# A change to a kernel

A Trainium2 kernel in raw Bass. Each change is traced through the code before it is run; then its result is given, and at the end why.

## The inputs

From the reference program:

~~~python
D_MODEL = 1024
BATCH = 1
SEQ = 256
DEPTH = 2
N_A = DEPTH // 2
N_B = DEPTH - N_A
CONV_W = 3
HEAD_DIM = 64
N_HEADS = D_MODEL // HEAD_DIM
N_KV_HEADS = 4
GROUP = N_HEADS // N_KV_HEADS
WINDOW = 128
BLOCK = 128
ROT_DIM = HEAD_DIM // 4
ROPE_THETA = 500000.0
D_FF = ((8 * D_MODEL // 3 + 255) // 256) * 256
EPS = 1e-6
NEG = -1e30
DEPTH_2 = 1
MLA_HEADS = 8
Q_LORA_RANK = 256
KV_LORA_RANK = 128
QK_NOPE_DIM = 64
QK_ROPE_DIM = 32
V_HEAD_DIM = 64
MLA_SCALE = (QK_NOPE_DIM + QK_ROPE_DIM) ** -0.5
Q_BLOCK = 128
RET_HEADS = 8
RET_HEAD_DIM = 64
RET_CHUNK = 128
D_MIX = MLA_HEADS * V_HEAD_DIM + RET_HEADS * RET_HEAD_DIM
D_FF_2 = 2816
ROPE_THETA_2 = 10000.0
IN_SIZES = (Q_LORA_RANK, KV_LORA_RANK, QK_ROPE_DIM,
            RET_HEADS * RET_HEAD_DIM, RET_HEADS * RET_HEAD_DIM,
            RET_HEADS * RET_HEAD_DIM, RET_HEADS * RET_HEAD_DIM)
D_IN = sum(IN_SIZES)
SPLIT_POINTS = tuple(int(s) for s in np.cumsum(IN_SIZES)[:-1])
_drawn_inputs = setup_inputs
def setup_inputs(seed=0):
    out = dict(first_inputs(seed))
    for name, value in second_inputs(seed + 1).items():
        if name != "x":
            out[name + "_2"] = value
    return out
def setup_inputs(seed=0):
    import zlib
    import numpy as np
    out = dict(_drawn_inputs(seed))
    spreads = {}
    factors = {'b_sinks': 4.022,
     'ffn1_norm_2': 8.0,
     'mix_norm_2': 7.213,
     'q_norm_2': 8.0,
     'kv_norm_2': 8.0,
     'ffn2_norm_2': 23.341}
    for name, (base, spread) in spreads.items():
        noise = np.random.default_rng([zlib.crc32(name.encode()), seed]).standard_normal(out[name].shape)
        drawn = base * np.exp(spread * noise) if base else spread * noise
        out[name] = __import__('jax').numpy.asarray(drawn.astype(out[name].dtype))
    for name, factor in factors.items():
        out[name] = (out[name] * factor).astype(out[name].dtype)
    return out
~~~

## The kernel

This version passes the check below. Parts that the changes do not touch are left out, as marked.

~~~python
import math
from contextlib import ExitStack
import numpy as np
import concourse.bass as bass
from concourse import mybir
F32 = mybir.dt.float32
F32R = mybir.dt.float32r
BF16 = mybir.dt.bfloat16
I32 = mybir.dt.int32
ALU = mybir.AluOpType
ACT = mybir.ActivationFunctionType
AX = mybir.AxisListType
P = 128
D = 1024
KT = D // P
SEQ = 256
# ... lines 17 to 21 left out
MLA_HEADS, NOPE, PE_DIM, QK = 8, 64, 32, 96
Q_RANK, KV_RANK = 256, 128
LATENT = Q_RANK + KV_RANK + PE_DIM
RET_HEADS, RHALF = 8, 32
MLA_SCALE = QK ** -0.5
# ... lines 27 to 54 left out
B_INDEX, C_INDEX, LAST = 2, 5, 7
# ... lines 56 to 104 left out
    for half in range(2):
# ... lines 106 to 463 left out
def walk_latent(step, freed):
# ... lines 465 to 478 left out
    step("squares", 1, C_INDEX)
    refill(step, freed, 2)
    projects(0, 0)
    step("gain", 1, C_INDEX, 0)
    step("rest", 1, C_INDEX, 0)
    step("gain", 1, C_INDEX, 1)
    step("rest", 1, C_INDEX, 1)
# ... lines 486 to 613 left out
    step("tail", 0, C_INDEX)
    walk_join(step, 0, C_INDEX)
# ... lines 616 to 618 left out
    walk_prep(step, 0, C_INDEX + 1)
    for kt in range(6, 8):
        output(1, kt)
    step("tail", 1, C_INDEX)
    walk_join(step, 1, C_INDEX)
# ... lines 624 to 642 left out
def build(nc, x_in, opening_in, stream, consts_in, table_in, pos_in, posts_in, out):
    with ExitStack() as ctx:
        def sem(name):
            return ctx.enter_context(nc.semaphore(name))
        def rows2(name):
            return [sem(f"{name}{t}") for t in range(2)]
        at = [(nc.sbuf_base + 63) // 64 * 64]
        def place(name, shape, dt, offset=None):
            size = int(np.prod(shape[1:])) * (2 if dt == BF16 else 4)
            if offset is None:
                offset = at[0]
                at[0] += (size + 63) // 64 * 64
            assert offset + size <= nc.sbuf_usable_end, (name, offset + size)
            return nc.alloc_sbuf_tensor_at(name, shape, dt, offset=offset)
# ... lines 657 to 670 left out
        pos_i = place("pos_i", [P, 2], I32)
        trig = place("trig", [P, 8, 64], F32)
        decay_t = place("decay_t", [P, 8, 16], F32)
        mx = [place(f"mx{t}", [P, 16], F32) for t in range(2)]
        negm = [place(f"negm{t}", [P, 16], F32) for t in range(2)]
        lsum = [place(f"lsum{t}", [P, 16], F32) for t in range(2)]
        lrec = [place(f"lrec{t}", [P, 16], F32) for t in range(2)]
        gn = [place(f"gn{i}", [P, 4, 8], F32) for i in range(2)]
        nsink = place("nsink", [P, 16], F32)
        at[0] += (w_high_at - at[0]) % 512
        actT_at = at[0]
        aTh = [place(f"aTh{t}", [P, 2, P], F32R) for t in range(2)]
        aTl = [place(f"aTl{t}", [P, 2, P], F32R) for t in range(2)]
        latTh = place("latTh", [P, 3, P], F32R, actT_at)
        latTl = place("latTl", [P, 3, P], F32R, actT_at + 3 * P * 4)
        union = at[0]
        hg = [place(f"hg{t}", [P, D], F32) for t in range(2)]
        gate = [place(f"gate{t}", [P, 256], F32) for t in range(2)]
        act = [place(f"act{t}", [P, 256], F32) for t in range(2)]
        aB = [place(f"aB{t}", [P, 256], F32) for t in range(2)]
        aF = [place(f"aF{t}", [P, 256], F32) for t in range(2)]
        cv = [place(f"cv{i}", [P, SEQ + 2], F32) for i in range(3)]
        yT = [place(f"yT{t}", [P, P], F32) for t in range(2)]
        first_w = place("first_w", [P, FIRST * CHUNK], F32)
        warm = place("warm", [P, 512], BF16)
        early = place("early", [P, EARLY * CHUNK], F32)
        at[0] = union
        qT = [place(f"qT{t}", [P, PAIRS, P], F32) for t in range(2)]
        qkv = [place(f"qkv{t}", [P, 1536], F32) for t in range(2)]
        kT = place("kT", [P, 2, SEQ], F32)
        x2h = [place(f"x2h{t}", [P, KT, P], F32R) for t in range(2)]
        x2l = [place(f"x2l{t}", [P, KT, P], F32R) for t in range(2)]
        sm = [place(f"sm{i}", [P, 4 * P + 4], F32) for i in range(2)]
        pr = [place(f"pr{i}", [P, 4 * P + 4], F32) for i in range(2)]
        prT = [place(f"prT{i}", [P, 4 * P], F32) for i in range(2)]
        xF = [place(f"xF{t}", [P, D], F32, union + 38 * 1024 + 4 * D * t) for t in range(2)]
        end_aTh = place("end_aTh", [P, 2, P], F32R, union + 34 * 1024)
# ... lines 708 to 719 stand in the diff
        mq_at = at[0]
        mq = place("mq", [P, MLA_HEADS, QK], F32)
        mk = place("mk", [P, MLA_HEADS, QK], F32)
        mv_at = at[0]
        mv = [place(f"mv{t}", [P, 512], F32) for t in range(2)]
        sq = [place(f"sq{i}", [P, 512], F32, mv_at + 2048 * i) for i in range(2)]
        roS = place("roS", [P, 4, SEQ], F32, lat_at)
        rqk_both = place("rqk", [P, 2, 1024], F32)
        rqk = [rqk_both[:, t, :] for t in range(2)]
        rv = [place(f"rv{t}", [P, 512], F32) for t in range(2)]
        p_at = at[0]
        mp = [place(f"mp{i}", [P, 2, SEQ], F32) for i in range(2)]
        latf = place("latf", [P, 3, P], F32, p_at)
        mpT_at = at[0]
        mpT = [place(f"mpT{i}", [P, 4 * P], F32) for i in range(2)]
        sd = [place(f"sd{i}", [P, 2, 2, SEQ], F32, p_at + i * 4096) for i in range(2)]
        yo = [place(f"yo{t}", [P, 512], F32, p_at + 2048 * t) for t in range(2)]
        ttmp = [place(f"ttmp{i}", [P, 2, 8, 16], F32, (p_at + 2048, p_at + 3072, mpT_at + 2048, mpT_at + 3072)[i]) for i in range(4)]
        late_ttmp = [place(f"late_ttmp{i}", [P, 2, 8, 16], F32, lat_at + 1024 * i) for i in range(4)]
        dm_at = [mq_at + 1536 * i for i in range(4)] + [mkT_at + 1536 * i for i in range(4)]
        dm = [place(f"dm{i}", [P, 3 * P], F32, dm_at[i]) for i in range(8)]
        dtmp = [place(f"dtmp{i}", [P, P], F32) for i in range(2)]
        ident = consts[:, C_ID:C_ID + P]
        feats = consts[:, C_FEATS:C_ROPE]
        rope1 = consts[:, C_ROPE:C_ROPE + 32].rearrange("p (t c f) -> p t c f", t=2, c=2)
        mask = consts[:, C_MASK:C_MASK + SEQ]
        inv_freq = consts[:, C_INV:C_INV + 32]
        rel = consts[:, C_REL:C_HALF]
        half_mean = consts[:, C_HALF:CONSTS]
        ss = [stat[:, 50 + 2 * t:52 + 2 * t] for t in range(2)]
        ms = [stat[:, 2 + t:3 + t] for t in range(2)]
        rr = [stat[:, 4 + t:5 + t] for t in range(2)]
        pss = [stat[:, 54 + 2 * t:56 + 2 * t] for t in range(2)]
        ss_end = stat[:, 58:59]
        pms = [stat[:, 8 + t:9 + t] for t in range(2)]
        prr = [stat[:, 10 + t:11 + t] for t in range(2)]
        lss = [stat[:, 12 + 2 * t:14 + 2 * t] for t in range(2)]
# ... lines 757 to 761 left out
        ang, kang, tang, cang, cosT, sinT = (trig[:, i, :] for i in range(6))
        cos2 = cosT.rearrange("p (t f) -> p t f", t=2)
        sin2 = sinT.rearrange("p (t f) -> p t f", t=2)
        lg_r2, lg_ax, lg_e, lg_s, lg_z, lg_p, lg = (decay_t[:, i, :] for i in range(7))
        pD = [ctx.enter_context(nc.psum_tensor(f"pD{t}", [P, D], F32)) for t in range(2)]
        pG = [ctx.enter_context(nc.psum_tensor(f"pG{t}", [P, 512], F32)) for t in range(2)]
        pT = [ctx.enter_context(nc.psum_tensor(f"pT{t}", [P, 512], F32)) for t in range(2)]
        w_loaded = [sem(f"w_loaded{i}") for i in range(RAW)]
        early_loaded = [sem(f"early_loaded{i}") for i in range(EARLY)]
        w_high_done = sem("w_high_done")
        w_split = sem("w_split")
        w_freed = sem("w_freed")
        first_loaded = [sem(f"first_loaded{i}") for i in range(len(STAGES))]
        first_done1, warm_ready = sem("first_done1"), sem("warm_ready")
        half_low = sem("half_low")
        h_loaded = rows2("h_loaded")
        xt_loaded, x_gained = [sem(f"xt_loaded{i}") for i in range(len(STAGES))], sem("x_gained")
        ident_loaded, tables_loaded = sem("ident_loaded"), sem("tables_loaded")
        post_loaded = sem("post_loaded")
        out_by_act, out_by_dve, out_stored = sem("out_by_act"), sem("out_by_dve"), sem("out_stored")
        out_by_pool, end_w1 = sem("out_by_pool"), sem("end_w1")
        d_quarter, end_m, end_weights = sem("d_quarter"), sem("end_m"), sem("end_weights")
        h_ready, ss_ready, r_ready = (rows2(n) for n in ("h_ready", "ss_ready", "r_ready"))
        pss_ready, pr_ready = (rows2(n) for n in ("pss_ready", "pr_ready"))
        hT_psum, hg_ready, xh_ready, xT_left, xT_right = (rows2(n) for n in ("hT_psum", "hg_ready", "xh_ready", "xT_left", "xT_right"))
        g_done0, d_done0 = sem("g_done0"), sem("d_done0")
        d_half = rows2("d_half")
        gate_ready, act_ready, actT_psum = (rows2(n) for n in ("gate_ready", "act_ready", "actT_psum"))
        cuT_ready, conv_done, ah_ready, aT_ready = (rows2(n) for n in ("cuT_ready", "conv_done", "ah_ready", "aT_ready"))
        halo_and_logs = sem("halo_and_logs")
        aB_ready, aF_moved = rows2("aB_ready"), rows2("aF_moved")
        hB_ready, hF_moved, hF_sent = sem("hB_ready"), rows2("hF_moved"), rows2("hF_sent")
        proj_done0 = sem("proj_done0")
        qkv_ready, rope_done, qkT_psum = rows2("qkv_ready"), sem("rope_done"), rows2("qkT_psum")
        kqT_act, kqT_dve = sem("kqT_act"), rows2("kqT_dve")
        s_done, sm_ready, p_ready, pn_ready = sem("s_done"), sem("sm_ready"), sem("p_ready"), sem("pn_ready")
        sink_set = sem("sink_set")
        pT_psum, pT_ready, pv_done = sem("pT_psum"), sem("pT_ready"), sem("pv_done")
# ... lines 800 to 807 stand in the diff
        rrope_done = rows2("rrope_done")
        rB_ready, rT_moved, rT_sent = sem("rB_ready"), sem("rT_moved"), sem("rT_sent")
        dm_exp, dm_ready = sem("dm_exp"), sem("dm_ready")
        rs_psum, sd_ready, rpv_done = sem("rs_psum"), sem("sd_ready"), sem("rpv_done")
        rgate, silu_ready = sem("rgate"), sem("silu_ready")
        gn_var, gn_r, gs_ready = sem("gn_var"), sem("gn_r"), sem("gs_ready")
        sq_ready, var_psum, ros_ready, yo_ready = sem("sq_ready"), sem("var_psum"), sem("ros_ready"), sem("yo_ready")
        catT_psum, cath_ready, catT_ready = sem("catT_psum"), rows2("cath_ready"), rows2("catT_ready")
        angles_ready, sincos_ready = sem("angles_ready"), sem("sincos_ready")
        pool_chain, ve_chain = sem("pool_chain"), sem("ve_chain")
        e_ready = sem("e_ready")
        def slot(c):
            return c % RING * CHUNK
        def split_count(c, shift=0):
            return c + 1 + shift * RING
        def split_done(eng, c, shift=0):
            eng.wait_ge(w_split, split_count(c, shift))
        def raw_of(c):
            if RAW <= c < RAW + EARLY:
                return early[:, (c - RAW) * CHUNK:(c - RAW + 1) * CHUNK]
            return raw[:, c % RAW * CHUNK:(c % RAW + 1) * CHUNK]
        def x_number(p, second=0):
            return p + second + (1 if p > B_INDEX else 0)
        def x_made(eng, t, number, halves=(0, 1)):
            for half in halves:
                eng.wait_ge((xT_left, xT_right)[half][t], number + 1)
        def freed_by(ph, b, out_part):
            return ph.d_chunk(b) + ph.kd if out_part else ph.g_chunk(b) + ph.cg
        def beside(ph, t, b):
            return ph in (FFN2, FFN3, FFN4) and t == 0 and b == 1
        def turned_in_product(ph, t, b):
            return ph in ((FFN2, FFN3, FFN4) if t == 0 else (FFN1, FFN2, FFN3)) and turned_by_pe(ph, t, b)
        def turned_h(t, p, half):
            if t == 1 and p == FFN3.index:
                return pD[1][:, 512 * half:512 * half + 512]
            return (pG, pT)[half][t][:]
        def act_parts(ph, t, b):
# ... lines 845 to 878 left out
        def unit(x, n, p, extra):
            count, keys = heads_of(n)[3:]
            wide = P * keys + 1
            return x[p][:, 0:count * wide].rearrange("p (x k) -> p x k", x=count)[:, :, 0:wide - 1 + extra]
# ... lines 883 to 975 left out
        def _(pool):
# ... lines 977 to 1032 left out
            def second_low(t, half, ph):
                if t and half:
                    low_right(t, x2h, x2l, x_number(B_INDEX, 1))
# ... lines 1036 to 1041 left out
            def parts(t, p, ph):
                low_right(t, xTh, xTl, x_number(p))
# ... lines 1044 to 1047 left out
            def rest(t, p, half, ph):
                if half:
                    low_right(t, xTh, xTl, x_number(p))
# ... lines 1051 to 1060 left out
                pool.wait_ge(hB_ready, MOVED.index((t, p, half)) + 1)
                first = 512 * half
                for a in range(2, 4):
                    pool.dma_start(xF[t][:, first + 128 * a:first + 128 * a + 128],
                                   hg[t][32 * a:32 * a + 32, first:first + 512]).then_inc(hF_sent[half], 16)
            def reload(k, ph):
                for t in range(2):
                    pool.wait_ge(h_ready[t], 2 * (k + 1))
                if k == MIX.index:
                    tables()
                if k == POST_NORMS - 1:
                    pool.wait_ge(rs_psum, 4)
                pool.dma_start(post[:], posts_in[k + 1].partition_broadcast(P)).then_inc(post_loaded, 16)
            def rope(t, part, ph):
                if t == 0 and part == 0:
                    return
                pool.wait_ge(qkv_ready[t], 2 + part)
                n = 8 if part else 12
                qk = qkv[t][:, (1024 if part else 256):(1536 if part else 1024)].rearrange("p (a f) -> p a f", f=HD)
                a, b = qk[:, :, 0:ROT_HALF], qk[:, :, ROT_HALF:2 * ROT_HALF]
                co, si = (rope1[:, t, i, :].unsqueeze(1).broadcast_to([P, n, ROT_HALF]) for i in range(2))
                tmp = [x[:, 0:n, :] for x in rtmp]
                pool.wait_ge(rope_done, 2 * (2 * part + t))
                pool.tensor_tensor(tmp[0], a, co, ALU.mult)
                pool.tensor_tensor(tmp[1], b, si, ALU.mult)
                pool.tensor_tensor(tmp[2], b, co, ALU.mult)
                link(pool.tensor_tensor(tmp[3], a, si, ALU.mult))
                pool.tensor_tensor(a, tmp[0], tmp[1], ALU.subtract).then_inc(rope_done, 1)
                pool.tensor_tensor(b, tmp[2], tmp[3], ALU.add).then_inc(rope_done, 1)
            def S(n, ph):
                for p in range(2):
                    if n == 0:
                        pool.wait_ge(tables_loaded, 48)
                    else:
                        pool.wait_ge(p_ready, exps_until(n - 1, p))
                    _, _, _, count, keys = heads_of(n)
                    pool.tensor_copy(unit(sm, n, p, 1)[:, :, P * keys:P * keys + 1],
# ... lines 1098 to 1109 stand in the diff
                pool.wait_ge(dm_exp, 3 * (hd + 1))
                pool.tensor_tensor(dm[hd][:, P:2 * P], dm[hd][:, P:2 * P], dtmp[hd % 2][:], ALU.mult).then_inc(dm_ready, 1)
            def GNvar(part, ph):
                g = gn[part]
                pool.wait_ge(gn_var, part + 1)
                pool.tensor_tensor(g[:, 3, :], g[:, 2, :], half_neg, ALU.pow).then_inc(gn_r, 1)
            def finish(ph):
                def weighted(t, cols):
                    return pool.tensor_tensor(hg[t][:, cols], h[t][:, cols], post[:, cols], ALU.mult)
                pool.wait_ge(post_loaded, 16 * (POST_NORMS + 1))
                for half in range(2):
                    pool.wait_ge(h_ready[0], 2 * FFN4.index + half + 1)
                    weighted(0, slice(512 * half, 512 * half + 512)).then_inc(end_weights, 1)
                pool.wait_ge(end_m, 1)
                pool.tensor_tensor(rr[0], ms[0], half_neg[:, 0:1], ALU.pow).then_inc(end_weights, 1)
                pool.wait_ge(end_weights, 3)
                pool.tensor_scalar(hg[0][:, 0:512], hg[0][:, 0:512], rr[0], None, ALU.mult).then_inc(out_by_pool, 1)
                pool.wait_ge(end_m, 2)
                pool.tensor_tensor(rr[1], ms[1], half_neg[:, 0:1], ALU.pow).then_inc(end_weights, 1)
            def RV(t, ph):
                pool.wait_ge(ms_psum, 4 * (t + 1))
                for part in range(2):
                    pool.wait_ge(rB_ready, 2 * t + part + 1)
                    for a in range(2, 4):
                        dst = rkT[:, t, :, a, :] if part else rqT[:, t, a, :, :]
                        pool.dma_start(dst, block_turned(t, part)[32 * a:32 * a + 32, :]).then_inc(rT_sent, 16)
            steps = {f.__name__: f for f in (start, RV, parts, squares, rest, norm, early_tables, second_low, spread, reload, finish, tail, rope, S, LAT, VC, decay, GNvar)}
            in_loop = ("G", "D", "T", "Y", "R")
            def step(name, *args, ph=None):
                if name in steps:
                    steps[name](*args, ph)
            walk(NoLoop(), lambda name, *a, ph=None: None if name in in_loop else step(name, *a, ph=ph))
        @block.scalar
        def _(sc):
            def split_high(c, static, shift):
                if RAW <= static < RAW + EARLY:
                    sc.wait_ge(early_loaded[static - RAW], 16)
# ... lines 1147 to 1186 left out
            def parts(t, p, ph):
                high_parts(t, xTh, 2 * x_number(p))
# ... lines 1189 to 1193 left out
            def gain(t, p, half, ph):
                high_part(t, xTh, 2 * x_number(p), half)
            def second(t, half, ph):
                high_part(t, x2h, 2 * x_number(B_INDEX, 1), half)
# ... lines 1198 to 1302 left out
                sc.activation(xTh[t][:, 4 * a:4 * a + 4, :].rearrange("p k r -> p (k r)"),
                              pv_bank(t, a), ACT.Copy).then_inc(aoh_ready[t], 1)
            def X(i, t, c, ph):
                if c == 3 and i < 4 and (i, t) != (2, 1):
                    copied(i, t)
            def copied(i, t):
                x_product(sc, i, t)
                if i == 0:
                    sc.wait_ge(r_ready[t], C_INDEX + 1)
                dst = [lat[t][:], rqk[t][:, 0:512], rqk[t][:, 512:1024], rv[t][:]][i]
                sc.activation(dst, x_bank(i, t)[:, 0:LATENT if i == 0 else 512], ACT.Copy, scale=rr[t]).then_inc(x_out[t], 1)
            def LAT(t, ph):
                sc.wait_ge(x_out[t], 1)
                sc.activation(junk[t][:, 0:Q_RANK], lat[t][:, 0:Q_RANK], ACT.Square, accum_out=lss[t][:, 0:1]).then_inc(lat_ss, 1)
                sc.activation(junk[t][:, Q_RANK:Q_RANK + KV_RANK], lat[t][:, Q_RANK:Q_RANK + KV_RANK], ACT.Square,
                              accum_out=lss[t][:, 1:2]).then_inc(lat_ss, 1)
                sc.wait_ge(latf_ready, t + 1)
                if t == 1:
                    sc.wait_ge(proj_done0, 7)
                sc.activation(latTh[:], latf[:], ACT.Copy).then_inc(lath_ready, 1)
            def U(t, ph):
                if t == 1:
                    sc.wait_ge(w_freed, C_U + 2)
                    sc.wait_ge(mT_psum, 2)
                else:
                    sc.wait_ge(proj_done0, 7)
                sc.wait_ge(lr_ready, t + 1)
                for half in range(2):
                    sc.activation(mq[:, 4 * half:4 * half + 4, :], (pG, pT)[half][0][:, 0:384].rearrange("p (a f) -> p a f", a=4),
                                  ACT.Copy, scale=lrr[t][:, 0:1]).then_inc(u_out, 1)
                if t == 1:
                    sc.wait_ge(w_freed, C_U + 3)
                sc.activation(mk[:, :, 0:NOPE], pG[1][:].rearrange("p (a f) -> p a f", a=8), ACT.Copy,
                              scale=lrr[t][:, 1:2]).then_inc(u_out, 1)
                sc.activation(mv[t][:], pT[1][:], ACT.Copy, scale=lrr[t][:, 1:2]).then_inc(u_out, 1)
                if t == 1:
                    copied(2, 1)
# ... lines 1340 to 1346 stand in the diff
                if v == 1:
                    sc.wait_ge(rrope_done[1], 1)
                sc.wait_ge(mmax_ready, v + 1)
                if v >= 2:
                    sc.wait_ge(mpT_psum, v - 1)
                for x in range(2):
                    hd = 2 * j + x
                    sc.activation(mp[v % 2][:, x, :], pG[v % 2][:, SEQ * x:SEQ * (x + 1)], ACT.Exp, bias=negm[t][:, hd:hd + 1],
                                  scale=MLA_SCALE, accum_out=lsum[t][:, hd:hd + 1]).then_inc(mp_ready, 1)
            def MPT(v, ph):
                sc.wait_ge(mpT_psum, v + 1)
                if v >= 2:
                    sc.wait_ge(mpv_done, v - 1)
                sc.activation(mpT[v % 2][:], pT[v % 2][:], ACT.Copy).then_inc(mpT_ready, 1)
            def decay(hd, ph):
                f, b = lg[:, hd:hd + 1], lg[:, 8 + hd:9 + hd]
                if hd == 0:
                    sc.wait_ge(halo_and_logs, 4)
                    sc.wait_ge(mT_psum, 4)
                if hd == 4:
                    sc.wait_ge(ms_psum, 8)
                if hd >= 2:
                    sc.wait_ge(dm_ready, hd - 1)
                sc.activation(dm[hd][:, P:3 * P], rel[:, 0:2 * P], ACT.Exp, scale=f).then_inc(dm_exp, 1)
                sc.activation(dtmp[hd % 2][:], rel[:, 2 * P:3 * P], ACT.Exp, scale=b).then_inc(dm_exp, 1)
                sc.activation(dm[hd][:, 0:P], rel[:, 3 * P:4 * P], ACT.Exp, scale=b).then_inc(dm_exp, 1)
            def gate_r(t, ph):
                x_product(sc, 4, t)
                sc.wait_ge(rB_ready, 2 * t + 2)
                sc.activation(rqk[t][:, 512:1024], pD[t][:, 0:512], ACT.Copy, scale=rr[t]).then_inc(rgate, 1)
            def silu(ph):
                for t in range(2):
                    sc.wait_ge(rgate, t + 1)
                sc.activation(rqk_both[:, :, 512:1024], rqk_both[:, :, 512:1024], ACT.Silu).then_inc(silu_ready, 1)
            def MAT(t, ph):
                x_product(sc, 4, t)
                sc.wait_ge(mpv_done, 4 * (t + 1))
# ... lines 1384 to 1397 left out
        def _(ve):
# ... lines 1399 to 1424 left out
            def gained_stage(t, a, b):
                cols = slice(P * a, P * b)
                src = xt[:, P * (2 * a + t * (b - a)):P * (2 * a + (t + 1) * (b - a))]
                g = feats[:, a:b].unsqueeze(2).broadcast_to([P, b - a, P])
                return ve.tensor_tensor(hg[t][:, cols].rearrange("p (k r) -> p k r", k=b - a), src.rearrange("p (k r) -> p k r", k=b - a),
                                        g, ALU.mult)
            def gained(t, col, half, src):
                g = feats[:, col + 4 * half:col + 4 * half + 4].unsqueeze(2).broadcast_to([P, 4, P])
                ve.tensor_tensor(hg[t][:, 512 * half:512 * half + 512].rearrange("p (k r) -> p k r", k=4),
                                 src.rearrange("p (k r) -> p k r", k=4), g, ALU.mult).then_inc(hg_ready[t], 1)
            def gained_spread(t, p, col, half):
# ... lines 1436 to 1438 left out
                g = feats[:, col + 4 * half:col + 4 * half + 4].unsqueeze(2).unsqueeze(3).broadcast_to([P, 4, 4, 32])
# ... lines 1440 to 1462 left out
            def parts(t, p, ph):
                low_left(t, xTh, xTl, x_number(p))
# ... lines 1465 to 1474 left out
            def rest(t, p, half, ph):
                if half == 0:
                    low_left(t, xTh, xTl, x_number(p))
            def second(t, half, ph):
                x_made(ve, t, x_number(B_INDEX), (half,))
                gained_half(t, B_INDEX, GAIN["q"], half)
            def second_low(t, half, ph):
                if half == 0:
                    low_left(t, x2h, x2l, x_number(B_INDEX, 1))
                elif t == 0:
                    ve.wait_ge(xh_ready[0], 2 * x_number(B_INDEX, 1) + 2)
# ... lines 1486 to 1524 left out
            def join(t, k, half, ph):
# ... lines 1526 to 1532 left out
                branch, factor = (hg, prr[t]) if k < POST_NORMS else (pD, 1.0 if k == C_INDEX else 0.5)
# ... lines 1534 to 1571 left out
            def rope(t, part, ph):
# ... lines 1573 to 1577 left out
                co, si = (rope1[:, t, i, :].unsqueeze(1).broadcast_to([P, 12, ROT_HALF]) for i in range(2))
# ... lines 1579 to 1587 left out
            def S(n, ph):
                t, _, _, count, keys = heads_of(n)
                ve.wait_ge(s_done, n + 1)
                for p in range(2):
# ... lines 1592 to 1594 left out
                    for x in range(count):
                        chain(ve.tensor_tensor_reduce(unit(sm, n, p, 0)[:, x, :], pT[p][:, P * keys * x:P * keys * (x + 1)],
                                                      mask[:, P * (1 - t):SEQ], HD ** -0.5, NEG, ALU.add, ALU.max,
# ... lines 1598 to 1600 left out
            def N(n, ph):
                t, _, _, count, keys = heads_of(n)
                for p in range(2):
# ... lines 1604 to 1607 left out
                    ve.tensor_tensor(unit(pr, n, p, 0), unit(pr, n, p, 0),
                                     lrec[t][:, cols].unsqueeze(2).broadcast_to([P, count, P * keys]), ALU.mult).then_inc(pn_ready, 1)
# ... lines 1610 to 1614 left out
            def LAT(t, ph):
                ve.wait_ge(latT_psum, t + 1)
                g = feats[:, GAIN_LAT:GAIN_LAT + 3].unsqueeze(2).broadcast_to([P, 3, P])
# ... lines 1618 to 1620 left out
            def RROPE(t, part, ph):
# ... lines 1622 to 1625 left out
                co, si = (x[:, t, :].rearrange("p (u f) -> p u f", u=2).unsqueeze(2).broadcast_to([P, 2, 8, 16]) for x in (cos2, sin2))
                if t or part:
                    ve.wait_ge(rrope_done[t if part else 0], 1 if part else 2)
                if t and part:
                    products(x1, x2, co, si, [x[:] for x in late_ttmp])
                else:
                    rotate(x1, x2, co, si, [x[:] for x in ttmp]).then_inc(rrope_done[t], 1)
            def ret_halves(t, part):
                z = rqk[t][:, 512 * part:512 * part + 512].rearrange("p (h u m f) -> p h u m f", h=2, u=2, m=8)
                return z[:, 0], z[:, 1]
            def RB(t, part, ph):
                ve.wait_ge(rrope_done[t], part + 1)
                ve.transpose(block_turned(t, part), rqk[t][:, 512 * part:512 * part + 512]).then_inc(rB_ready, 1)
            def RSUM(ph):
                sums(*ret_halves(1, 1), [x[:] for x in late_ttmp]).then_inc(rrope_done[1], 1)
            def rotate(x1, x2, co, si, tmp):
                products(x1, x2, co, si, tmp)
                return sums(x1, x2, tmp)
            def products(x1, x2, co, si, tmp):
                chain(ve.tensor_tensor(tmp[0], x1, co, ALU.mult))
                chain(ve.tensor_tensor(tmp[1], x2, si, ALU.mult))
                chain(ve.tensor_tensor(tmp[2], x1, si, ALU.mult))
                chain(ve.tensor_tensor(tmp[3], x2, co, ALU.mult))
            def sums(x1, x2, tmp):
                joined()
                chain(ve.tensor_tensor(x1, tmp[0], tmp[1], ALU.subtract))
                return ve.tensor_tensor(x2, tmp[2], tmp[3], ALU.add)
            def turns(t):
                return [x[:, t, 0:32:2] for x in (cos2, sin2)]
            def u_tmp():
                return [mpT[0][:, i * 128:i * 128 + 128].rearrange("p (a f) -> p a f", a=8) for i in range(4)]
            def KPE(t, ph):
                half = PE_DIM // 2
                if t == 0:
                    ve.wait_ge(sincos_ready, 2)
                else:
                    ve.wait_ge(x_out[1], 1)
                    ve.wait_ge(mT_psum, 2)
# ... lines 1664 to 1679 stand in the diff
                ve.wait_ge(ms_psum, v + 1)
                chain(ve.tensor_reduce(mx[t][:, 2 * j:2 * j + 2], pG[v % 2][:].rearrange("p (x k) -> p x k", x=2), AX.X, ALU.max,
                                       negate=True))
                joined()
                ve.tensor_scalar(negm[t][:, 2 * j:2 * j + 2], mx[t][:, 2 * j:2 * j + 2], MLA_SCALE, None, ALU.mult).then_inc(mmax_ready, 1)
            def MN(v, ph):
                t, j = v // 4, v % 4
                ve.wait_ge(mp_ready, 2 * (v + 1))
                chain(ve.reciprocal(lrec[t][:, 2 * j:2 * j + 2], lsum[t][:, 2 * j:2 * j + 2]))
                joined()
                ve.tensor_tensor(mp[v % 2][:], mp[v % 2][:], lrec[t][:, 2 * j:2 * j + 2].unsqueeze(2).broadcast_to([P, 2, SEQ]),
                                 ALU.mult).then_inc(mn_ready, 1)
            def VC(t, ph):
                ve.wait_ge(x_out[t], 4)
                chain(ve.tensor_reduce(gn[t][:, 0, :], rv[t][:].rearrange("p (a f) -> p a f", f=HD), AX.X, ALU.add))
                joined()
                ve.tensor_scalar(gn[t][:, 0, :], gn[t][:, 0, :], 1.0 / HD, None, ALU.mult).then_inc(vm_ready, 1)
            def RM(i, ph):
                ve.wait_ge(rs_psum, i + 1)
                if i == 0:
                    ve.wait_ge(mpT_psum, 8)
                if i == 1:
                    ve.wait_ge(mpv_done, 8)
                if i >= 2:
                    ve.wait_ge(rpv_done, i - 1)
                ve.wait_ge(dm_ready, 2 * i + 2)
                for jt in range(2):
                    for x in range(2):
                        ve.scalar_tensor_tensor(sd[i % 2][:, x, jt, :], pG[x][:, SEQ * jt:SEQ * (jt + 1)], HD ** -0.5,
                                                dm[2 * i + x][:, P * (1 - jt):P * (3 - jt)], ALU.mult, ALU.mult).then_inc(sd_ready, 1)
            def GNvar(part, ph):
                ve.wait_ge(var_psum, part + 1)
                ve.tensor_scalar(gn[part][:, 2, :], pT[0][:, 8 * part:8 * part + 8], EPS, None, ALU.add).then_inc(gn_var, 1)
            def GNout(part, ph):
                gated = rqk_both[:, :, 512 + 256 * part:768 + 256 * part].rearrange("p t (a f) -> p t a f", f=HD)
                r = gn[part][:, 3, :].rearrange("p (t a) -> p t a", t=2).unsqueeze(3).broadcast_to([P, 2, 4, HD])
                ve.wait_ge(silu_ready, 1)
# ... lines 1717 to 1736 left out
        def _(pe):
# ... lines 1738 to 1800 left out
            def G(t, b, shift, ph):
# ... lines 1802 to 1810 left out
                if not ph.mixer:
                    for i in range(ph.cg):
                        low_ready = None
                        if b == 0 and i % 2 == 0:
                            low_ready = high_made(t, x_number(ph.index), i // 2)
# ... lines 1816 to 1826 left out
                for kt in range(KT):
                    low_ready = None
                    if b == (1 if ph.mixer else 0) and kt % 4 == 0:
                        low_ready = high_made(t, x_number(ph.index), kt // 4)
# ... lines 1831 to 1900 left out
            def proj(j, t, c, ph):
# ... lines 1902 to 1904 left out
                if j == 2 and c == 0:
                    x_made(pe, t, x_number(B_INDEX, 1))
                elif j < 2 and c % 2 == 0:
                    low_ready = high_made(t, x_number(B_INDEX, j), c // 2)
# ... lines 1909 to 1925 left out
            def S(n, ph):
                t, a, first, count, keys = heads_of(n)
                if n == 0:
                    x_made(pe, 1, x_number(B_INDEX, 1))
# ... lines 1930 to 1984 left out
            def X(i, t, c, ph):
                n = LATENT if i == 0 else 512
                low_ready = None
                if i == 0 and c % 2 == 0:
                    low_ready = high_made(t, x_number(C_INDEX), c // 2)
                if c == 0 and i > 0 and (i, t) != (1, 0):
                    pe.wait_ge(x_out[t], i)
                w = C_X[i] + c
                mm = chunk_passes([(x_bank(i, t)[:, 0:n], xTh[t][:, kt, :], xTl[t][:, kt, :], slot(w) + 512 * (kt % 2), n, kt == 0, kt == KT - 1)
                                      for kt in (2 * c, 2 * c + 1)], low_ready, split_count(w) if t == 0 else None)
                if t == 1:
                    mm.then_inc(w_freed, 1)
                elif c == 3:
                    mm.then_inc(proj_done0, 1)
            def LAT_(t, ph):
                pe.wait_ge(x_out[t], 1)
                for k in range(3):
                    mm = turned(pD[t][:, 512 + P * k:512 + P * (k + 1)], lat[t][:, P * k:P * (k + 1)])
                mm.then_inc(latT_psum, 1)
            def U(t, ph):
                pe.wait_ge(latT_ready, t + 1)
                if t == 1:
                    pe.wait_ge(mqT_ready, 2)
                    pe.wait_ge(mkT_ready, 2)
                else:
                    x_made(pe, 1, x_number(C_INDEX))
                for k in range(3):
                    w = C_U + k
                    if t == 0:
                        split_done(pe, w)
                    for half in range(2):
                        if k < 2:
                            mm = three_passes((pG, pT)[half][0][:, 0:384], latTh[:, k, :], latTl[:, k, :], slot(w) + 384 * half, 384,
                                              k == 0, k == 1)
                        else:
                            mm = three_passes((pG, pT)[half][1][:], latTh[:, k, :], latTl[:, k, :], slot(w) + 512 * half, 512, True, True)
                    if t == 1:
                        mm.then_inc(w_freed, 1)
# ... lines 2023 to 2029 stand in the diff
                    for hd in range(MLA_HEADS):
                        mm = turned((pG, pT)[hd // 4][i][0:QK, hd % 4 * P:(hd % 4 + 1) * P], src[:, hd, :])
                    mm.then_inc(mT_psum, 1)
# ... lines 2033 to 2038 stand in the diff
                if v >= 2:
                    pe.wait_ge(mp_ready, 2 * (v - 1))
                for x in range(2):
                    hd = 2 * j + x
                    mm = pe.matmul(pG[v % 2][:, SEQ * x:SEQ * (x + 1)], mqT[:, t, hd, :], mkT[:, hd, :],
                                   start=True, stop=True)
                mm.then_inc(ms_psum, 1)
            def MPT(v, ph):
                pe.wait_ge(mn_ready, v + 1)
                if v >= 2:
                    pe.wait_ge(mpT_ready, v - 1)
                for x in range(2):
                    for kt in range(2):
                        mm = turned(pT[v % 2][:, (2 * x + kt) * P:(2 * x + kt + 1) * P], mp[v % 2][:, x, P * kt:P * (kt + 1)])
                mm.then_inc(mpT_psum, 1)
            def MPV(v, ph):
                t, j = v // 4, v % 4
                pe.wait_ge(mpT_ready, v + 1)
                for kt in range(2):
                    for x in range(2):
                        hd = 2 * j + x
                        mm = pe.matmul(pD[t][HD * x:HD * (x + 1), 512 + P * j:512 + P * (j + 1)], mv[kt][:, HD * hd:HD * (hd + 1)],
                                       mpT[v % 2][:, (2 * x + kt) * P:(2 * x + kt + 1) * P], start=kt == 0, stop=kt == 1)
                mm.then_inc(mpv_done, 1)
            def RS(i, ph):
                if i == 0:
                    pe.wait_ge(mp_ready, 16)
                    pe.wait_ge(rT_moved, 128)
                    pe.wait_ge(rT_sent, 128)
                else:
                    pe.wait_ge(sd_ready, 4 * i)
                for jt in range(2):
                    for x in range(2):
                        part = slice(HD * x, HD * (x + 1))
                        mm = pe.matmul(pG[x][:, SEQ * jt:SEQ * (jt + 1)], rkT[part, jt, i, :, :].rearrange("p a j -> p (a j)"), rqT[part, :, :, i, :],
                                       start=True, stop=True)
                mm.then_inc(rs_psum, 1)
            def RPV(i, ph):
# ... lines 2077 to 2079 left out
                for jt in range(2):
                    pe.wait_ge(sd_ready, 4 * i + 2 * jt + 2)
                    for x in range(2):
                        hd = 2 * i + x
                        mm = pe.matmul(pT[i // 2][HD * x:HD * (x + 1), SEQ * (i % 2):SEQ * (i % 2 + 1)], rv[jt][:, HD * hd:HD * (hd + 1)],
                                       sd[i % 2][:, x, jt, :], start=jt == 0, stop=jt == 1)
                mm.then_inc(rpv_done, 1)
            def VAR(part, ph):
# ... lines 2088 to 2092 left out
                for i in range(2):
                    for t in range(2):
                        first = 8 * part + 4 * t + 2 * i
                        mm = pe.matmul(pT[0][:, first:first + 2], sq[part][:, SEQ * i + P * t:SEQ * i + P * (t + 1)], half_mean,
# ... lines 2097 to 2118 left out
    half, k, i, q = np.ix_(range(2), range(4), range(32), range(4))
# ... lines 2120 to 2123 left out
def weight_chunks(w):
    parts = []
    def sliced(cols, pad=0, spread=False):
# ... lines 2127 to 2130 left out
        wide = cols.reshape(KT, P, -1).transpose(1, 0, 2).reshape(P, -1)
        return list(wide.reshape(P, -1, CHUNK).transpose(1, 0, 2))
    def blocks(ph, inputs, output):
        found = {}
        wide = ph.cols // len(inputs)
        for b in range(ph.nb):
            cols = np.concatenate([m[:, wide * b:wide * (b + 1)] for m in inputs], axis=1)
# ... lines 2138 to 2161 left out
    parts.extend(sliced(w_in[:, 0:LATENT], 512 - LATENT, C_INDEX in BOTH_SPREAD))
    uq, ukv = w["w_uq_2"][0], w["w_ukv_2"][0].reshape(KV_RANK, MLA_HEADS, 2, HD)
    pad = np.zeros((P, CHUNK - uq.shape[1]), uq.dtype)
    for i in range(4):
# ... lines 2166 to 2169 left out
        parts.extend(sliced(cols[:, turned_heads()] if i < 2 else cols, 0, C_INDEX in BOTH_SPREAD))
# ... lines 2171 to 2177 left out
def shape_constants(feats):
# ... lines 2179 to 2183 left out
    angle = (np.arange(SEQ, dtype=f32)[:, None] * inv[None, :]).astype(f32)
# ... lines 2185 to 2196 left out
def kernel(**inputs):
# ... lines 2198 to 2204 left out
    feats = np.ascontiguousarray(np.concatenate(
        [by_feature(g) for g in (w["a_pre_norm"][0], w["ffn_pre_norm"][0], w["kv_norm"], w["b_pre_norm"][0])]
        + [by_spread(w["ffn_pre_norm"][1], FFN2.index), by_spread(w["ffn1_norm_2"][0], FFN3.index), by_spread(w["mix_norm_2"][0], C_INDEX)]
# ... lines 2208 to 2212 left out
    arrays = {
# ... lines 2214 to 2217 left out
        "table": np.ascontiguousarray(np.broadcast_to(row, (P, TAB))),
# ... lines 2219 to 2224 left out
    out = nc.dram_tensor("out", (SEQ, D), F32, kind="ExternalOutput").ap()
    build(nc, *args, out)
    result = run_bass_kernel_spmd(nc, [{f"in_{k}": a for k, a in arrays.items()}], core_ids=[0])
    return result.results[0]["out"].reshape(1, SEQ, D)
~~~

## The check

Each version is built for the chip and then run in the instruction-level simulator with its race detector on. The run must end, and the outputs must be finite and agree with the reference within bounds. A version can fail by a data race, a semaphore race, a deadlock, NaN or inf, wrong values, a read of memory that it has not written, or a refusal by the build. The simulator fills memory that was never written with NaN and refuses most reads of bytes that still belong to an earlier tile.

## Change 1, to the kernel above

~~~diff
--- before.py
+++ after.py
@@ -708,12 +708,13 @@
         end_aTl = place("end_aTl", [P, 2, P], F32R, union + 35 * 1024)
         rtmp = [place(f"rtmp{i}", [P, 12, ROT_HALF], F32, actT_at + 384 * i) for i in range(4)]
         at[0] = union
-        mqT = place("mqT", [QK, 2, MLA_HEADS, P], F32)
+        mqT = place("mqT", [P, 2, MLA_HEADS, P], F32)
         rT = place("rT", [P, 2, 2, 512], F32, union)
         rqT = rT[:, :, 0, :].rearrange("p t (a m j) -> p t a m j", a=4, m=4)
         rkT = rT[:, :, 1, :].rearrange("p t (m a j) -> p t m a j", a=4, m=4)
         mkT_at = at[0]
-        mkT = place("mkT", [QK, MLA_HEADS, SEQ], F32)
+        mkT = place("mkT", [P, MLA_HEADS, SEQ], F32)
+        turned_pads = place("turned_pads", [P, 4, 1024], F32, union)
         lat_at = at[0]
         lat = [place(f"lat{t}", [P, LATENT], F32) for t in range(2)]
         at[0] = lat_at + 4 * P * 8
@@ -800,8 +801,8 @@
         aoh_ready, aoT_ready = (rows2(n) for n in ("aoh_ready", "aoT_ready"))
         x_out, lat_ss, lr_ready = rows2("x_out"), sem("lat_ss"), sem("lr_ready")
         latT_psum, latf_ready, lath_ready, latT_ready = (sem(n) for n in ("latT_psum", "latf_ready", "lath_ready", "latT_ready"))
-        u_out, mqk_ready, mT_psum = sem("u_out"), rows2("mqk_ready"), sem("mT_psum")
-        mqT_ready, mkT_ready = sem("mqT_ready"), sem("mkT_ready")
+        u_out, mqk_ready, mT_psum = sem("u_out"), sem("mqk_ready"), sem("mT_psum")
+        mqT_ready, mkT_ready, pads_zero = sem("mqT_ready"), sem("mkT_ready"), sem("pads_zero")
         ms_psum, mmax_ready, mp_ready = sem("ms_psum"), sem("mmax_ready"), sem("mp_ready")
         mpT_psum, mpT_ready, mpv_done = sem("mpT_psum"), sem("mpT_ready"), sem("mpv_done")
         mn_ready, vm_ready, vc_ready = sem("mn_ready"), sem("vm_ready"), sem("vc_ready")
@@ -1098,12 +1099,20 @@
                                      table[:, T_SINK:T_SINK + 16][:, columns(n, p)].unsqueeze(2)).then_inc(sink_set, 1)
             def LAT(t, ph):
                 pool.wait_ge(lat_ss, 2 * t + 2)
+                if t == 1:
+                    pool.wait_ge(pads_zero, 4)
                 link(pool.tensor_scalar(lms[t][:, 0:1], lss[t][:, 0:1], 1.0 / Q_RANK, EPS, ALU.mult, ALU.add))
                 link(pool.tensor_scalar(lms[t][:, 1:2], lss[t][:, 1:2], 1.0 / KV_RANK, EPS, ALU.mult, ALU.add))
                 pool.tensor_tensor(lrr[t], lms[t], half_neg[:, 0:2], ALU.pow).then_inc(lr_ready, 1)
+                if t == 0:
+                    pool.wait_ge(lr_ready, 1)
+                    for r in range(2):
+                        x_made(pool, r, x_number(C_INDEX))
+                    for i in range(4):
+                        pool.memset(turned_pads[QK:P, i, :], 0.0).then_inc(pads_zero, 1)
             def VC(t, ph):
                 pool.wait_ge(vm_ready, t + 1)
-                pool.wait_ge(mn_ready, 4 * t + 3)
+                pool.wait_ge(mn_ready, 4 * t + (3 if t == 0 else 4))
                 z = rv[t][:].rearrange("p (a f) -> p a f", f=HD)
                 pool.tensor_tensor(z, z, gn[t][:, 0, :].unsqueeze(2).broadcast_to([P, RET_HEADS, HD]), ALU.subtract).then_inc(vc_ready, 1)
             def decay(hd, ph):
@@ -1340,7 +1349,7 @@
             def MT(t, ph):
                 sc.wait_ge(mT_psum, 2 * t + 1)
                 for half in range(2):
-                    sc.activation(mqT[:, t, 4 * half:4 * half + 4, :],
+                    sc.activation(mqT[0:QK, t, 4 * half:4 * half + 4, :],
                                   (pG, pT)[half][0][0:QK, :].rearrange("p (a r) -> p a r", a=4), ACT.Copy).then_inc(mqT_ready, 1)
             def ME(v, ph):
                 t, j = v // 4, v % 4
@@ -1664,16 +1673,16 @@
                 kp = lat[t][:, Q_RANK + KV_RANK:LATENT]
                 chain(rotate(kp[:, 0:half], kp[:, half:PE_DIM], *turns(t), [x[:, 0, :] for x in u_tmp()]))
                 joined()
-                ve.tensor_copy(mk[:, :, NOPE:QK], kp.unsqueeze(1).broadcast_to([P, MLA_HEADS, PE_DIM])).then_inc(mqk_ready[t], 1)
+                ve.tensor_copy(mk[:, :, NOPE:QK], kp.unsqueeze(1).broadcast_to([P, MLA_HEADS, PE_DIM])).then_inc(mqk_ready, 1)
             def U(t, ph):
                 half = PE_DIM // 2
                 ve.wait_ge(u_out, 4 * t + 2)
                 wide = [x.unsqueeze(1).broadcast_to([P, 8, half]) for x in turns(t)]
-                rotate(mq[:, :, NOPE:NOPE + half], mq[:, :, NOPE + half:QK], *wide, u_tmp()).then_inc(mqk_ready[t], 1)
+                rotate(mq[:, :, NOPE:NOPE + half], mq[:, :, NOPE + half:QK], *wide, u_tmp()).then_inc(mqk_ready, 1)
             def MT(t, ph):
                 ve.wait_ge(mT_psum, 2 * t + 2)
                 for half in range(2):
-                    ve.tensor_copy(mkT[:, 4 * half:4 * half + 4, P * t:P * (t + 1)],
+                    ve.tensor_copy(mkT[0:QK, 4 * half:4 * half + 4, P * t:P * (t + 1)],
                                    (pG, pT)[half][1][0:QK, :].rearrange("p (a r) -> p a r", a=4)).then_inc(mkT_ready, 1)
             def MS(v, ph):
                 t, j = v // 4, v % 4
@@ -2023,7 +2032,7 @@
                 if t == 0:
                     mm.then_inc(proj_done0, 1)
             def MT(t, ph):
-                pe.wait_ge(mqk_ready[t], 2)
+                pe.wait_ge(mqk_ready, 2 * t + 2)
                 for i, src in enumerate((mq, mk)):
                     if i == 1:
                         pe.wait_ge(u_out, 4 * t + 4)
@@ -2033,6 +2042,7 @@
             def MS(v, ph):
                 t, j = v // 4, v % 4
                 if v == 0:
+                    pe.wait_ge(pads_zero, 4)
                     for r in range(2):
                         pe.wait_ge(mqT_ready, 2 * r + 2)
                         pe.wait_ge(mkT_ready, 2 * r + 2)
~~~

### Trace

**Step 1. The hunks in order.**
- Tiles: `mqT` and `mkT` grow from 96 to 128 partitions. `turned_pads` [P,4,1024] F32 is placed at `union`.
- Semaphores: `mqk_ready` goes from a pair to one, and `pads_zero` is new.
- Pool `LAT`: for t=0 it adds waits on `lr_ready`, `xT_left` and `xT_right`, then four memsets of partitions 96..127. For t=1 it waits for `pads_zero` 4.
- Pool `VC`: for t=1 the wait on `mn_ready` rises from 7 to 8.
- Scalar and vector `MT`: the destinations are sliced to `0:QK`.
- Vector `KPE` and `U`: they increment the single `mqk_ready`.
- PE `MT`: it waits for `2 * t + 2`.
- PE `MS`: at v=0 it also waits for `pads_zero` 4. Its operands `mqT[:, t, hd, :]` and `mkT[:, hd, :]` now span 128 partitions.

**Step 2. Do the addresses line up?**
`mqT` takes 2·8·128·4 = 8192 bytes per partition, and `mkT` takes 8·256·4 = 8192. Together they are union+0 to union+16384. `turned_pads` takes 4·1024·4 = 16384 at `union`, so it covers exactly both. Its explicit offset leaves `at[0]` alone. The size in `place` uses `shape[1:]`, so 96 to 128 partitions moves no later tile. `lat_at` keeps its value and no space is lost.

**Step 3. Are all the pad elements that the matmul reads written?**
Memset i=0 covers partitions 96..127 of `mqT` for t=0 (bytes 0..4095). i=1 covers t=1 (4096..8191). i=2 covers `mkT` heads 0..3 (8192..12287), and i=3 covers heads 4..7. Partitions 0..95 come from the two `MT` steps: half 0 writes heads 0..3, half 1 writes heads 4..7, and `mkT` gets columns 0..127 at t=0 and 128..255 at t=1. Rows 96..127 add zero times zero, so the scores keep their value. The PSUM sources stay `[0:QK, :]` against `mqT[0:QK, ...]`, so the shapes match.

**Step 4. Legality.**
The memset runs on Pool, on SBUF, from partition 96 over 32 partitions of fp32. No PSUM is touched. The matmul contracts over 128 partitions with moving width 256, output [128,256], which fits the array. The start partition is 0 for both operands.

**Step 5. Can the memset strike live data of the earlier union tenants?**
The first 16384 bytes also hold `hg` (8192), then `gate`, `act`, `aB` and `aF` at 2048 each. That ends at exactly 16384, so `cv`, `first_w` and `early` lie beyond. `xF` sits at +38 KiB. The live tenant near this point is `hg`, which holds the gained h for C_INDEX. The memset waits `x_made(pool, r, x_number(C_INDEX))` for r=0 and 1. `x_number(5)` = 6, so `xT_left` and `xT_right` must each reach 7 in both rows. The low parts are the last product of that chain: block turn into `hg`, DMA to `xF`, gain into `hg`, high part, low part. The pool DMA that reads `hg[t][32 * a:32 * a + 32, ...]` with a=3 touches exactly partitions 96..127. Its `hF_sent` is what stands between the copy and use of `xF`, though the consuming wait is left out. The FFN3 uses of `gate`, `act`, `aB` and `aF` precede the D products and joins that make h for phase C.

Is anything else in those bytes guarded only later? The old scalar `MT(0)` write rested on PE `U(0)` with `x_made(pe, 1, x_number(C_INDEX))`, and on t=0 through X. The new memset takes both rows directly, an equally strong point for `hg`.

**Step 6. Later tenants of the pads.**
`rT` lies over `mqT`. Its t=0 part is 2·512·4 = 4096 bytes, the same as `mqT` t=0. Pool `RV(t)` writes it after `ms_psum` 4·(t+1). For t=0 that is after MS 0..3, the last readers of that half, pads included. For t=1 it waits 8. `dm[4..7]` begin at `mkT_at`, and scalar `decay(4)` waits `ms_psum` 8. Both follow MS(0), which waited `pads_zero` 4, so neither can precede the memsets. That closes the write-after-write.

**Step 7. Can pool hang in `LAT(0)`?**
`lr_ready` 1 is raised by the `pow` issued just before it. `x_made` for r=1 needs pool's own `rest(1, C, 1)` and vector's `rest(1, C, 0)`. The printed walk has `projects(0, 0)`, `gain`/`rest` 1,0, then `gain`/`rest` 1,1. The `LAT` step is in the omitted lines. Since it needs `lat_ss` 2, hence `x_out[0]`, hence X(0, 0), it belongs after `projects(0, 0)`, and the printed `rest` lines follow that call directly. A `LAT` hidden inside `projects` is not shown. On the printed order both right halves are already in pool's queue. PE `U(0)` needs the same row 1 anyway. Vector `rest` stands ahead of later steps in its own queue, so it does not depend on pool passing `LAT(0)`.

**Step 8. Single `mqk_ready`: can a wrong increment meet the wait?**
KPE(0) and U(0) bring it to 2, KPE(1) and U(1) to 4. PE `MT(0)` waits 2. KPE(1) waits `mT_psum` 2, which PE raises only in `MT(0)` after that wait. U(1) needs `u_out` 6, and scalar `U(1)` also waits `mT_psum` 2. So at the first wait only the two t=0 increments can have happened. At `MT(1)`, 4 means all of them. One engine increments it throughout.

**Step 9. `pads_zero`.**
Four increments, total 4; both waits ask for 4. Pool `LAT(1)` waits on its own earlier work. PE waits in MS(0) for memsets that do not depend on MS.

**Step 10. `VC(1)` waiting for 8.**
MN(v) increments once per v=0..7, so 8 is reachable. Does MN(7) need pool work behind `VC(1)`? MN(7) needs `mp_ready` 16, from ME(7), which needs `mmax_ready` 8, `mpT_psum` 6 and MS(7). None of these waits names `vc_ready`. One indirect route exists: scalar `decay(hd)` waits `dm_ready` hd-1. If such a decay stood before ME(7) while pool's matching decay stood behind `VC(1)`, the engines would lock. The walk that places them is left out, so this remains a residual risk. `vc_ready` has no printed consumer before MN(7), and `RPV`'s opening lines are left out. RM waits `mpT_psum` 8 at i=0, which is past MN(7) already. For data, the longer wait only orders more.

**Step 11. Weighing.**
No certain fault was found. The riskiest new access is the memset over `hg`'s partitions 96..127, closed by `x_made(pool, r, x_number(C_INDEX))` for both rows. The read of the pads is closed by `pe.wait_ge(pads_zero, 4)`. The open remainder is a deadlock through the hidden position of `VC(1)` or `LAT(0)` in the walk. The forecast is a pass, with that deadlock as the likeliest alternative.

Verdict before the run: it passes the check (chance of passing: 82 in 100).

### Result

The version read memory that it had not written, or went out of bounds.

~~~text
RuntimeError: Attempt to read data for sbuf tensor mqT_126 (id: 83) accessed memory that's potentially conflicting with
  - turned_pads_129 (line 656, 
~~~

## Trying a fix

The message, cut after `(line 656, `, names a read of `mqT_126`; the number 656 goes with `turned_pads_129`. Line 656 is the allocation in `place`. `turned_pads` is a third tile over the 16384 bytes of `mqT` and `mkT`. Pool `LAT(0)` zeroes partitions 96..127 through it, so those bytes belong to `turned_pads`. The two `MT` steps write only `0:QK`. PE `MS` at v=0 then reads all 128 partitions of `mqT[:, t, hd, :]`, pads included. The wait for `pads_zero` 4 orders the events but does not change the owner. The added `turned_pads` line and its memsets set this off; step 3 checked addresses, not owners. The repair must write the pads through the tiles that are read. `mkT[:, hd, :]` has the same slip, so both are mended.

~~~diff
--- before.py
+++ after.py
@@ -715,5 +715,4 @@
         mkT_at = at[0]
         mkT = place("mkT", [P, MLA_HEADS, SEQ], F32)
-        turned_pads = place("turned_pads", [P, 4, 1024], F32, union)
         lat_at = at[0]
         lat = [place(f"lat{t}", [P, LATENT], F32) for t in range(2)]
@@ -1109,6 +1108,7 @@
                     for r in range(2):
                         x_made(pool, r, x_number(C_INDEX))
-                    for i in range(4):
-                        pool.memset(turned_pads[QK:P, i, :], 0.0).then_inc(pads_zero, 1)
+                    for i in range(2):
+                        pool.memset(mqT[QK:P, i, :, :], 0.0).then_inc(pads_zero, 1)
+                        pool.memset(mkT[QK:P, 4 * i:4 * i + 4, :], 0.0).then_inc(pads_zero, 1)
             def VC(t, ph):
                 pool.wait_ge(vm_ready, t + 1)
~~~

Each pad now belongs to the tile that the matmul reads. Two memsets over `mqT` and two over `mkT` cover the same 16384 bytes and still raise `pads_zero` to 4, so no wait or later address changes. The refused read came after `LAT(0)` had to finish, which speaks against a deadlock there. A deadlock at `VC(1)` could still have been hidden by the first fault. A pass is more likely. Chance of passing: 82 in 100.

The patched version passed the check.

The run confirms that zeroing the pads through `mqT` and `mkT` passes, with the wait on `pads_zero` 4 unchanged; the patched version was not run on a chip. The program does the same as before: equal zeros in the same 16384 bytes, at the same point. The patch so only quiets the check. It gives up the name `turned_pads` and no overlap. The `mkT` half was not tested alone, so its need is not proven.

## Why change 1 failed

The deciding rule comes from the check's statement: most reads are refused when their bytes still belong to an earlier tile. A wait gives order, not ownership. Before the change both tiles had `QK` partitions, so the matmul read only rows that the `MT` steps had written under the same names.

Only the checker objects: by the code, the addresses coincide, every pad is zeroed, and `pe.wait_ge(pads_zero, 4)` precedes the matmul.

The trace in hindsight. Step 3 failed. It asked "Are all the pad elements that the matmul reads written?" and closed on byte coverage: "Memset i=0 covers partitions 96..127 of `mqT` for t=0". It assumed that a write through `turned_pads` counts as a write of `mqT`. Setting the writers of each name beside its reader shows the failure before the run. Step 11 repeated the error: "The read of the pads is closed by `pe.wait_ge(pads_zero, 4)`" settles order alone.

Step 5 also counted only the first tenants of the union. `qT` starts at the same `union`, with `qkv` placed after it, and neither was visited. The deadlock that steps 10 and 11 kept open sits in waits that the patched version has unchanged, and that version finished in the simulator.

To carry over. When a change writes bytes, padding or data, through one tensor and reads them through another that overlaps it, check for each name that the rows read were last written under that same name; matching addresses and a semaphore wait do not satisfy this checker.
